# A change to a kernel

A Trainium2 kernel in raw Bass. Each change is traced through the code before it is run; then its result is given, and at the end why.

## The inputs

From the reference program:

~~~python
D_MODEL = 1024
BATCH = 1
SEQ = 512
DEPTH = 2
DEC_BATCH = 8
DEC_SEQ = 16
PAST_LEN = 1024
CHUNK = 64
N_MIXERS = 2
N_ATTN = (DEPTH + 1) // 2
N_GMLP = DEPTH // 2
N_HEADS = 8
HEAD_DIM = D_MODEL // N_HEADS
N_KV_HEADS = 2
ROPE_FRAC_DIV = 4
ROPE_THETA = 500000.0
N_IDX_HEADS = 8
IDX_DIM = 64
TOPK_MAX = 256
Q_BLOCK = 128
O_Q = N_HEADS * HEAD_DIM
O_K = O_Q + N_KV_HEADS * HEAD_DIM
O_V = O_K + N_KV_HEADS * HEAD_DIM
O_QI = O_V + N_IDX_HEADS * IDX_DIM
O_KI = O_QI + IDX_DIM
ATTN_PROJ = O_KI + N_IDX_HEADS
D_GM = D_MODEL
GM_GROUPS = 8
GM_CHUNK = 128
D_FF = 2816
CONV_W = 3
PLE_DIM = 256
EPS = 1e-6
NEG_INF = -1e30
kernel_name = 'hybrid_dsa_gmlp_streaming_step'
_drawn_inputs = setup_inputs
def setup_inputs(seed: int = 0) -> dict:
    key = jax.random.key(seed)
    ks = jax.random.split(key, 32)
    f32 = jnp.float32
    def nrm(k, shape, scale):
        return jax.random.normal(k, shape, f32) * scale
    def gain(k, shape):
        return 1.0 + 0.05 * jax.random.normal(k, shape, f32)
    return {
        'x_prompt': nrm(ks[0], (BATCH, SEQ, D_MODEL), 1.0),
        'x_sample': nrm(ks[1], (DEC_BATCH, DEC_SEQ, D_MODEL), 1.0),
        'cache_k': nrm(ks[2], (N_ATTN, DEC_BATCH, PAST_LEN, N_KV_HEADS, HEAD_DIM), 1.0),
        'cache_v': nrm(ks[3], (N_ATTN, DEC_BATCH, PAST_LEN, N_KV_HEADS, HEAD_DIM), 1.0),
        'cache_kidx': nrm(ks[4], (N_ATTN, DEC_BATCH, PAST_LEN, IDX_DIM), 1.0),
        'state_ffn_conv': nrm(ks[5], (DEPTH, DEC_BATCH, CONV_W - 1, 2 * D_FF), 1.0),
        'p_prompt': nrm(ks[6], (DEPTH, BATCH, SEQ, PLE_DIM), 1.0),
        'p_sample': nrm(ks[7], (DEPTH, DEC_BATCH, DEC_SEQ, PLE_DIM), 1.0),
        'norm_mix': gain(ks[8], (DEPTH, D_MODEL)),
        'attn_w_in': nrm(ks[9], (N_ATTN, D_MODEL, ATTN_PROJ), D_MODEL ** -0.5),
        'attn_q_norm': gain(ks[10], (N_ATTN, HEAD_DIM)),
        'attn_k_norm': gain(ks[11], (N_ATTN, HEAD_DIM)),
        'attn_w_out': nrm(ks[12], (N_ATTN, N_HEADS * HEAD_DIM, D_MODEL), (N_HEADS * HEAD_DIM) ** -0.5),
        'gmlp_w_in': nrm(ks[13], (N_GMLP, D_MODEL, 2 * D_GM), D_MODEL ** -0.5),
        'gmlp_v_norm': gain(ks[14], (N_GMLP, D_GM)),
        'gmlp_w_spatial': nrm(ks[15], (N_GMLP, GM_GROUPS, GM_CHUNK, GM_CHUNK), GM_CHUNK ** -0.5),
        'gmlp_b_spatial': gain(ks[16], (N_GMLP, GM_GROUPS, GM_CHUNK)),
        'gmlp_w_out': nrm(ks[17], (N_GMLP, D_GM, D_MODEL), D_GM ** -0.5),
        'norm_ffn': gain(ks[18], (DEPTH, D_MODEL)),
        'ffn_w_up': nrm(ks[19], (DEPTH, D_MODEL, 2 * D_FF), D_MODEL ** -0.5),
        'ffn_conv_w': nrm(ks[20], (DEPTH, CONV_W, 2 * D_FF), CONV_W ** -0.5),
        'ffn_conv_b': nrm(ks[21], (DEPTH, 2 * D_FF), 0.01),
        'ffn_w_down': nrm(ks[22], (DEPTH, D_FF, D_MODEL), D_FF ** -0.5),
        'norm_ple': gain(ks[23], (DEPTH, D_MODEL)),
        'ple_w_gate': nrm(ks[24], (DEPTH, D_MODEL, D_MODEL), D_MODEL ** -0.5),
        'ple_w_proj': nrm(ks[25], (DEPTH, PLE_DIM, D_MODEL), PLE_DIM ** -0.5),
    }
def setup_inputs(seed=0):
    import zlib
    import numpy as np
    out = dict(_drawn_inputs(seed))
    spreads = {}
    factors = {'attn_q_norm': 6.177, 'ffn_conv_b': 6.374, 'norm_ple': 5.291, 'gmlp_b_spatial': 2.678}
    for name, (base, spread) in spreads.items():
        noise = np.random.default_rng([zlib.crc32(name.encode()), seed]).standard_normal(out[name].shape)
        drawn = base * np.exp(spread * noise) if base else spread * noise
        out[name] = __import__('jax').numpy.asarray(drawn.astype(out[name].dtype))
    for name, factor in factors.items():
        out[name] = (out[name] * factor).astype(out[name].dtype)
    return out
~~~

## The kernel

This version passes the check below. Parts that the changes do not touch are left out, as marked.

~~~python
from contextlib import ExitStack
import concourse.bass as bass
from concourse import mybir
F32, F32R, BF16 = mybir.dt.float32, mybir.dt.float32r, mybir.dt.bfloat16
ACT = mybir.ActivationFunctionType
ALU = mybir.AluOpType
AX = mybir.AxisListType.X
P = 128
D = 1024
KC = D // P
TP, NB, TQ = 512, 8, 16
TS = NB * TQ
T = TP + TS
# ... lines 14 to 41 left out
def counts(keys):
    return {k: n + 1 for n, k in enumerate(keys)}
def phases():
    out = [("qkv", [KC] * 9), ("attn_out", [KC] * 4)]
    for l in range(2):
        if l:
            out += [("gmlp_v", [KC] * 4), ("gmlp_u", [KC] * 4), ("gmlp_out", [KC] * 4)]
        for q, n in enumerate(PARTS):
            out += [(f"up{l}{q}", [KC] * n), (f"down{l}{q}", [n] * 4)]
        out.append((f"ple{l}", [PC] + [KC] * 4))
    return out
PH = phases()
UNITS = [(name, i, k) for name, ks in PH for i, k in enumerate(ks)]
BASE = {}
for _n, (_name, _i, _k) in enumerate(UNITS):
# ... lines 57 to 69 left out
OPERANDS = ["mix0", "attn", "ffn0", "ple0", "mix1", "gate", "ffn1", "ple1"]
NORMS = ["mix0", "ffn0", "ple0", "mix1", "ffn1", "ple1"]
def bass_hybrid_step(nc, weights, xT_in, pT_in, gains_in, qkgain_in, rope_in, ident_in, onehot_in, qeq_in,
                     keyT_in, val_in, kidxT_in, pastT_in, convw_in, vgain_in, spat_in, spat_s_in, sbias_in,
                     yT_out, k_out, v_out, ki_out, gv_out, conv_out):
    with ExitStack() as ctx:
        def sb(name, shape, dt=F32, stack=ctx):
            return stack.enter_context(nc.sbuf_tensor(name, shape, dt))
        def sem(name):
            return ctx.enter_context(nc.semaphore(name))
        with ExitStack() as oh:
            onehot = sb("onehot", [P, NB * P], BF16, oh)
        with ExitStack() as ix:
# ... lines 83 to 88 left out
            qeq = sb("qeq", [P, TQ], F32, ix)
            found = sb("found", [P, 8], F32, ix)
            guess = sb("guess", [P, 2], mybir.dt.int32, ix)
        xT = sb("xT", [P, KC, T])
        w_raw = [sb(f"w_raw{i}", [P, KC * WU]) for i in range(2)]
        with ExitStack() as ix:
            relu_all = [sb(f"relu_s{i}", [P, KEYS], F32, ix) for i in range(3)] + [relu_last]
            relu_s = [relu_all[0:2], relu_all[2:4]]
            found_eq, found_rank = relu_all[0:2]
        with ExitStack() as ix:
# ... lines 99 to 111 stand in the diff
        pastT = sb("pastT", [P, 2 * FC, 2 * NB])
        tails = sb("tails", [P, 2 * FC, 2 * (NB + 1)])
        rcol = sb("rcol", [P, 8, TT])
        warm = sb("warm", [P, 1])
        at = ExitStack()
        qT = sb("qT", [P, H, T], F32, at)
        kT = sb("kT", [P, G, T], F32, at)
        vtok = sb("vtok", [P, TT, G * P], F32, at)
        qiT = sb("qiT", [P, HI // 2, TP], F32, at)
        q_smp = sb("q_smp", [P, NB, H * TQ], F32, at)
# ... lines 122 to 124 left out
        pj = ExitStack()
# ... lines 126 to 143 left out
        ad = ExitStack()
# ... lines 145 to 152 left out
        with ExitStack() as over:
# ... lines 154 to 161 left out
        with ExitStack() as over:
# ... lines 163 to 168 left out
        with ExitStack() as ff:
# ... lines 170 to 173 left out
        with ExitStack() as pl:
# ... lines 175 to 178 left out
        with ExitStack() as gm:
# ... lines 180 to 183 left out
        with ExitStack() as top:
# ... lines 185 to 197 left out
        psum = ctx.enter_context(nc.psum_tensor("psum", [P, 8, 512], F32))
        flat = psum[:, :, :].rearrange("p b c -> p (b c)")
# ... lines 200 to 203 left out
        by_proj = [u for u, (name, _, k) in enumerate(UNITS) if k == PC]
        by_act = [u for u, (name, _, _) in enumerate(UNITS) if name == "qkv"]
        wide = [u for u, (name, _, _) in enumerate(UNITS) if name == "gmlp_v"]
# ... lines 207 to 210 left out
        up_unit = {(l, off_part[q] + i): FIRST[f"up{l}{q}"] + i
                   for l in range(2) for q, n in enumerate(PARTS) for i in range(n)}
# ... lines 213 to 225 left out
        x_ready, n_x_ready = sem("x_ready"), counts([(s, n) for s in ("mix1", "out") for n in range(KC)])
        squared, n_squared = sem("squared"), counts(norm_keys)
        summed, n_summed = sem("summed"), counts(norm_keys)
        X_LOADS = [(0, 1), (1, 2), (2, 3), (3, 4), (4, 6), (6, 8)]
        W0_PARTS = [(0, 2), (2, 4), (4, 8)]
        s_x = [sem(f"s_x{i}") for i in range(len(X_LOADS))]
        x_load = {n: s_x[i] for i, (n0, n1) in enumerate(X_LOADS) for n in range(n0, n1)}
        s_gain = sem("s_gain")
        s_const = sem("s_const")
        s_const_pool = sem("s_const_pool")
        col_sum, n_col_sum = sem("col_sum"), counts(["mix0", "mix1"])
        col_ms, n_col_ms = sem("col_ms"), counts(["mix0", "mix1"])
        col_rms, n_col_rms = sem("col_rms"), counts(["mix0", "mix1"])
# ... lines 239 to 244 stand in the diff
        head_rms, n_head_rms = sem("head_rms"), counts(range(Q, V))
        head_inv, n_head_inv = sem("head_inv"), counts(range(Q, V))
        head_normed, n_head_normed = sem("head_normed"), counts(range(Q, V))
        z_done, n_z_done = sem("z_done"), counts(range(V))
        turned, n_turned = sem("turned"), counts([(i, e) for i in range(V) for e in range(1 if i == KI else 2)])
        turned_out, n_turned_out = sem("turned_out"), counts(list(n_turned))
        s_kout = sem("s_kout")
        s_vout = sem("s_vout")
        s_kiout = sem("s_kiout")
        idx_s = [(m, c, r) for m in range(NB // 2) for c in range(3) for r in range(2)]
# ... lines 255 to 336 left out
        def f32(ap):
            return ap.bitcast(F32)
# ... lines 339 to 344 left out
        def score_bank(s):
            if s < S1:
                return psum[:, 2, P:2 * P]
            return psum[:, (s - S1) % 3, 0:P * (att[s][1] + 1)]
        def turned_bank(s):
            if s < S1:
                return psum[:, 5, P:2 * P]
            return psum[:, 3 + (s - S1) % 3, 0:P * (att[s][1] + 1)]
# ... lines 353 to 366 left out
        def _(sp):
# ... lines 368 to 386 left out
            for i, (k0, k1) in enumerate(W0_PARTS):
# ... lines 388 to 434 left out
            for l in range(2):
# ... lines 436 to 438 left out
                first_ple = FIRST[f"ple{l}"]
                for u in range(done, first_ple):
                    if u == FIRST["gmlp_v"] + 2:
                        sp.wait_ge(x_ready, n_x_ready["mix1", KC - 1])
# ... lines 443 to 467 left out
        def index_pe(pe, turn, part_q):
            pe.wait_ge(free_act, n_free_act[INDEX_AFTER, 1])
            pe.wait_ge(turned_out, n_turned_out[KI, 0])
            def samples(m, c, k0, w):
# ... lines 472 to 483 left out
                for r in range(2):
                    rows = slice(DI * r, DI * r + DI)
                    pe.matmul(psum[:, sample_bank(m, c, r), 0:w], qi_two[rows, m, :], kidx_b[m % 2][rows, k0:k0 + w],
                              start=True, stop=True).then_inc(idx_s_ready, 1)
            def sel(m, c, k0, w):
# ... lines 489 to 492 left out
                for r in range(2):
                    k = m // 2 + 2 * r
                    last = pe.matmul(psum[32 * k:32 * k + 32, 4 + c, 0:w], w_sel[:, k, m % 2, :],
# ... lines 496 to 498 left out
            def head_pair(n):
# ... lines 500 to 504 left out
                for half in range(2):
                    j, h = idx_p[2 * n + half]
                    rows, w = slice(DI * half, DI * half + DI), P * (j + 1)
                    pe.matmul(psum[:, pair_bank(n) + half, 0:w], qiT[rows, h // 2, P * j:P * j + P],
# ... lines 509 to 515 left out
            for m in range(NB // 2):
                for c, (k0, w) in enumerate(chunks(KEYS)):
# ... lines 518 to 520 left out
            for c, (k0, w) in enumerate(chunks(KEYS)):
# ... lines 522 to 528 left out
        def attention_pe(pe, open_output):
            pe.wait_ge(free_act, n_free_act[LAST["qkv"], 1])
            pe.wait_ge(turned_out, len(n_turned_out))
            def scores(s):
# ... lines 533 to 550 left out
                for c, (k0, w) in enumerate(chunks(PAST)):
                    pe.matmul(psum[:, c, 0:w], onehot[:, P * a:P * a + P], bias_s[:, k0:k0 + w],
                              start=True, stop=False, skip_group_check=True)
                for c, (k0, w) in enumerate(chunks(KEYS)):
                    if k0 == PAST:
                        pe.wait_ge(exp_done, n_exp_done[s - 1])
                        for g in range(G):
                            pe.matmul(psum[64 * g:64 * g + 64, c, 0:w], onehot[:, P * a + 64 * g:P * a + 64 * g + 64],
                                      bias_s[:, k0:k0 + w], start=True, stop=False, skip_group_check=True)
                    for g in range(G):
                        last = pe.matmul(psum[64 * g:64 * g + 64, c, 0:w],
# ... lines 562 to 579 left out
            def weigh(s):
# ... lines 581 to 584 left out
                o = psum[:, 6 + s % 2, :]
# ... lines 586 to 597 left out
            def turn_rows(s):
                pe.wait_ge(o_scaled, n_o_scaled[s])
                pe.transpose(psum[:, 6 + s % 2, P:2 * P], o_row[s % 2][:, :], ident[:, :]).then_inc(o_turned, 1)
# ... lines 601 to 615 left out
        def _(pe):
# ... lines 617 to 662 left out
            def product_a(u, hi, lo, ready=None):
# ... lines 664 to 668 left out
                for j, tiles in enumerate((range(4), (4,))):
# ... lines 670 to 674 left out
                    if ready and j == 0:
                        for k in range(KC):
# ... lines 677 to 681 left out
                            for t in tiles:
                                out = psum[:, t // 2, WU * (t % 2):WU * (t % 2) + w]
                                for n, (x, ww) in enumerate(((hi, wh), (hi, wl), (lo, wh))):
# ... lines 685 to 691 left out
                    for t in tiles:
                        out = psum[:, 2 * j + t % 4 // 2, WU * (t % 2):WU * (t % 2) + w]
                        for k in range(KC):
                            for n, (x, ww) in enumerate(((hi, wh), (hi, wl), (lo, wh))):
# ... lines 696 to 701 left out
            def product_v(u, ready):
# ... lines 703 to 705 left out
                if u == wide[1]:
                    for k in range(KC // 2, KC):
                        ready(k)
                    col_stats("mix1")
                    row_stats("mix1")
                def part(t, k):
                    for n, (x, ww) in enumerate(((a_hi, wh), (a_hi, wl), (a_lo, wh))):
                        last = pe.matmul(psum[:, V_BANK[t], :].rearrange("p (a c) -> p a c", a=2),
# ... lines 714 to 716 left out
                if u == wide[0]:
                    for k in range(KC // 2):
                        ready(k)
                        for t in range(TT):
                            if k == 0 and V_BANK[t] < 4:
                                free(u, V_BANK[t] // 2)
                            last = part(t, k)
                    last.then_inc(product, 1)
                    return
                for t in range(TT):
                    if u == wide[2]:
                        pe.wait_ge(free_act, n_free_act[wide_end[0], t])
                    for k in range(KC // 2):
                        last = part(t, k)
# ... lines 731 to 734 left out
            def part_q(n):
# ... lines 736 to 742 left out
                out = psum[:, t // 2, WU * (t % 2):WU * (t % 2) + WU]
                for k in ((0, 1, 2), (3, 4, 5), (6, 7))[third]:
                    for i, (x, ww) in enumerate(((a_hi_0, wh), (a_hi_0, wl), (a_lo_0, wh))):
# ... lines 746 to 749 left out
            def product_ki(u, hi, lo):
# ... lines 751 to 753 left out
                for k in range(KC):
                    if k == 3:
                        pe.wait_ge(s_const, 16 * 5)
                        pe.wait_ge(s_const_pool, 2)
                        pe.transpose(psum[:, 5, P:2 * P], qkgain[:, 0, :], ident[:, :])
                        col_stats("mix0")
                    for n, (w, x) in enumerate(((wh, hi), (wh, lo), (wl, hi))):
                        for i in range(2):
                            last = pe.matmul(psum[0:WKI, 6 + i, 0:T // 2], w[:, k, :], x[:, k, i * T // 2:(i + 1) * T // 2],
                                             start=(k == 0 and n == 0), stop=(k == KC - 1 and n == 2))
                last.then_inc(product, 1)
            def turn_ki():
                u = KI
                pe.wait_ge(free_act, n_free_act[u, 0])
                for t in range(TT):
                    last = pe.transpose(psum[:, 3, WKI * t:WKI * t + WKI], z_ki[0:WKI, P * t:P * t + P],
# ... lines 770 to 772 left out
            def product_proj(u, l):
                wh = w_hi(u)[:, 0:PC * D].rearrange("p (k c) -> p k c", k=PC)
                wl = w_lo(u)[:, 0:PC * D].rearrange("p (k c) -> p k c", k=PC)
                lower_part(pe, u)
                pe.wait_ge(p_lo_ready, n_p_lo_ready[l])
                for c in range(KC):
                    if c < 2:
                        free(u, c)
                    else:
                        pe.wait_ge(proj_ready, n_proj_ready[l, c - 2])
                    for k in range(PC):
                        for n, (w, x) in enumerate(((wh, p_hi), (wh, p_lo), (wl, p_hi))):
                            for t0, t1 in ((0, SPLIT), (SPLIT, T)):
                                last = pe.matmul(tokens(c % 2, t0, t1), w[:, k, P * c:P * c + P], x[:, k, t0:t1],
# ... lines 787 to 796 stand in the diff
                for t in range(TT):
                    last = pe.matmul(psum[:, 5, t:t + 1], square_sum[:, P * t:P * t + P], ones[:, 0:1],
                                     start=True, stop=True)
                last.then_inc(col_sum, 1)
            def turn(i, e):
                if (i, e) not in n_turned:
                    return
                pe.wait_ge(z_done, n_z_done[i])
                before = [k for k in n_turned if k[1] == e and k[0] < i]
                if i == e == 0:
                    pe.wait_ge(col_ms, n_col_ms["mix0"])
# ... lines 808 to 818 left out
            def extra(u, j):
                name, i, _ = UNITS[u]
                if name == "qkv" and i == KI + 1 and j == 0:
# ... lines 822 to 824 left out
                    pe.transpose(psum[:, 7, 0:P], w_rows[:, :], ident[:, :]).then_inc(w_rows_turned, 1)
# ... lines 826 to 828 left out
                if name in ("up00", "up10") and i == 0 and j == 0:
                    row_stats(f"ffn{name[2]}")
# ... lines 831 to 836 left out
            def mix(n):
                if n == 0:
                    pe.wait_ge(row_rms, n_row_rms["mix1"])
# ... lines 840 to 851 left out
            for _ in range(AHEAD):
                pe.matmul(psum[:, 6, 0:P], ones[:, :], ones[:, :], start=True, stop=True)
# ... lines 854 to 864 left out
            for l in range(2):
                if l:
                    for i in range(4):
                        product_v(FIRST["gmlp_v"] + i, operand("mix1"))
# ... lines 869 to 872 left out
                for q, n in enumerate(PARTS):
                    for i in range(n):
                        product_b(FIRST[f"up{l}{q}"] + i, up_two[l],
                                  operand(f"ffn{l}") if q == i == 0 else None)
# ... lines 877 to 879 left out
                product_proj(FIRST[f"ple{l}"], l)
                row_stats(f"ple{l}")
                for i in range(4):
                    product_b(FIRST[f"ple{l}"] + 1 + i, up_two[l], operand(f"ple{l}") if i == 0 else None)
        def index_act(act, turn_out, take_q, split_hi, take_scores):
            def relu_pair(i):
                for n in (2 * i, 2 * i + 1):
# ... lines 887 to 890 left out
                    act.activation(relu_p[n % 2][:, 0:w_p], psum[:, pair_bank(i) + n % 2, 0:w_p], ACT.Relu, scale=DI ** -0.5)\
# ... lines 892 to 896 left out
            for m in range(NB // 2):
                for c, (k0, w) in enumerate(chunks(KEYS)):
# ... lines 899 to 901 left out
                    act.activation(relu_s[m % 2][0][:, k0:k0 + w], psum[:, sample_bank(m, c, 0), 0:w], ACT.Relu,
                                   scale=DI ** -0.5).then_inc(relu_s_act, 1)
                    if (m, c) == (1, 1):
                        split_hi(BESIDE + 1)
# ... lines 906 to 913 left out
        def attention_act(act, split_hi):
            after_projection(act)
            def turn_out_probs(s):
# ... lines 917 to 920 left out
                if kind == "p":
                    w = a + 1
                    src = turned_bank(s).rearrange("p (i r) -> p i r", r=P)
                    act.activation(probsT[s % 2][:, 0:w, :], src, ACT.Copy).then_inc(pt_taken, 1)
                else:
                    act.activation(probsT[s % 2][:, 0:8, :], flat[:, 1536:2560].rearrange("p (i r) -> p i r", r=P), ACT.Copy)
                    act.activation(probsT[s % 2][0:TQ, 8, :], flat[0:TQ, 2560:2688], ACT.Copy).then_inc(pt_taken, 1)
            def take_out(s):
# ... lines 929 to 934 left out
                o = psum[:, 6 + s % 2, 0:P]
                act.wait_ge(sum_inverse, n_sum_inverse[s])
                act.activation(o_row[s % 2][:, :], o, ACT.Copy, scale=stat[:, 3, s:s + 1]).then_inc(o_scaled, 1)
            def take_turned(s):
                kind, a, h = att[s]
                act.wait_ge(o_turned, n_o_turned[s])
                o = psum[:, 6 + s % 2, P:2 * P]
                if kind == "p":
                    act.activation(qT[:, h, P * a:P * a + P], o, ACT.Copy).then_inc(out_taken, 1)
                else:
                    act.activation(qT[:, :, TP + TQ * a:TP + TQ * a + TQ], o.rearrange("p (h q) -> p h q", q=TQ), ACT.Copy)\
                       .then_inc(out_taken, 1)
            for s in range(NA + 3):
# ... lines 948 to 951 left out
                    act.wait_ge(neg_max, n_neg_max[s])
                    if s >= 2:
                        act.wait_ge(pt_ready, n_pt_ready[s - 2])
                    act.activation(probs[s % 2][:, 0:w], src, ACT.Exp, bias=stat[:, 1, s:s + 1],
                                   accum_out=stat[:, 2, s:s + 1]).then_inc(exp_done, 1)
                if s == S1 - 3:
                    split_hi(FIRST["attn_out"])
                if 1 <= s <= NA:
                    turn_out_probs(s - 1)
                if s >= 3:
# ... lines 962 to 969 stand in the diff
                    root_col("mix1")
                    root_row("mix1")
                    act.activation(warm[:, :], eps[:, :], ACT.Gelu_apprx_tanh)
                    act.wait_ge(col_inv, n_col_inv["mix1"])
                    act.wait_ge(summed, n_summed["mix1", KC - 1])
                split_hi(u + 1)
                if u not in wide_end:
                    continue
                for t in range(TT):
                    act.wait_ge(product, n_product[u, t])
                    c = 2 * WU * (i // 2)
                    act.activation(v_tok[:, t, c:c + 2 * WU], psum[:, V_BANK[t], :], ACT.Gelu_apprx_tanh,
                                   scale=rcol[:, 4, t:t + 1]).then_inc(free_act, 1)
                    if i == 3:
                        act.wait_ge(free_act, n_free_act[u, t])
                        if t:
                            act.wait_ge(v_sq, n_v_sq[t - 1])
                        act.activation(junk, v_tok[:, t, :], ACT.Square, accum_out=rcol[:, 5, t:t + 1]).then_inc(v_sq, 1)
            act.wait_ge(v_sq, len(n_v_sq))
            act.activation(rcol[:, 6, :], rcol[:, 5, :], ACT.Sqrt, bias=eps[:, 0:1], scale=1.0 / D).then_inc(v_rms, 1)
            for i in range(4):
                split_hi(FIRST["gmlp_u"] + i + 1)
                for n in (2 * i, 2 * i + 1):
                    act.wait_ge(free_dve, n_free_dve[FIRST["gmlp_u"] + i, n % 2])
                    act.activation(u_act[:, :], u_act[:, :], ACT.Gelu_apprx_tanh).then_inc(u_gelu, 1)
                    act.wait_ge(gated, n_gated[n])
                    operand_hi("gate", n, g_hi, u_act[:, :])
            for i in range(4):
                split_hi(FIRST["gmlp_out"] + i + 1)
                for n in (2 * i, 2 * i + 1):
                    act.wait_ge(free_dve, n_free_dve[FIRST["gmlp_out"] + i, n % 2])
                    operand_hi("ffn1", n, a_hi, xT[:, n, :], 4)
                    square_x("ffn1", n)
        @block.scalar
        def _(act):
            act.dma_start(gains[:, :, :], gains_in).then_inc(s_gain, 16)
            act.wait_ge(s_const_pool, 2)
            act.activation(warm[:, :], eps[:, :], ACT.Copy)
            def split_hi(u):
                if u >= NU:
                    return
                n = (OFFSET[u + 1] - OFFSET[u]) // P
                act.wait_ge(w_loaded[u % 2], 16 * loads_until(u))
                if u >= 2:
                    act.wait_ge(product, n_product[u - 2, products_of[u - 2] - 1])
                act.activation(w_hi(u)[:, 0:n], w_raw[u % 2][:, 0:n], ACT.Copy).then_inc(w_hi_ready, 1)
            def operand_hi(stage, n, dst, src, gain=None):
                act.activation(dst[:, n, :], src, ACT.Copy, scale=1.0 if gain is None else gains[:, gain, n:n + 1])\
                   .then_inc(op_hi, 1)
            def square_x(norm, n):
                k = norm_keys.index((norm, n))
# ... lines 1021 to 1026 stand in the diff
                               bias=eps[:, 0:1], scale=1.0 / D).then_inc(row_rms, 1)
            def root_col(norm):
                act.wait_ge(col_ms, n_col_ms[norm])
                act.activation(rcol[:, 1, :], rcol[:, 0, :], ACT.Sqrt).then_inc(col_rms, 1)
            act.wait_ge(s_gain, 16)
            for n in range(KC):
                act.wait_ge(x_load[n], 16)
                operand_hi("mix0", n, a_hi_0, xT[:, n, :], 0)
                if n in (0, 1, 3):
                    part = min(n, 2)
                    k0, k1 = W0_PARTS[part]
                    cols = slice(WU * k0, WU * k1)
                    act.wait_ge(s_w0[part] if part < 2 else w_loaded[0], 16)
                    act.activation(w_hi(0)[:, cols], w_raw[0][:, cols], ACT.Copy).then_inc(w0_hi if part < 2 else w_hi_ready, 1)
                if n >= 4:
                    square_x("mix0", n - 4)
            split_hi(1)
            for n in range(KC - 4, KC):
# ... lines 1045 to 1050 stand in the diff
                    for h in range(2):
                        last = act.activation(head_sq[:, :], z[i % 2][:, t, P * h:P * h + P], ACT.Square,
                                              accum_out=hstat[:, 0, 2 * t + h:2 * t + h + 1])
                        last.then_inc(head_sum, 1)
                        heads_summed[0] += 1
                        act.wait_ge(head_sum, heads_summed[0])
            heads_summed = [0]
            def take_q(g):
                i = BESIDE
                if g == 0:
                    act.wait_ge(turned, n_turned[i - 2, 0])
                    act.wait_ge(s_kiout, 32)
                act.wait_ge(product, n_product[i, g])
                for t in GROUPS[g]:
                    last = act.activation(z[i % 2][:, t, :], psum[:, t // 2, WU * (t % 2):WU * (t % 2) + WU],
                                          ACT.Copy, scale=rcol[:, 4, t:t + 1])
                last.then_inc(free_act, 1)
            def project(i):
                if 2 <= i < V and i != BESIDE:
                    split_hi(i + 1)
                if i == 0:
                    split_hi(2)
                    root_col("mix0")
# ... lines 1074 to 1077 left out
                if i == KI:
                    act.wait_ge(product, n_product[i, 0])
                    act.activation(halves(z_ki[0:WKI, :]), psum[0:WKI, 6:8, 0:T // 2], ACT.Copy).then_inc(free_act, 1)
                    act.wait_ge(product, n_product[i, 1])
                    for t in range(TT):
                        last = act.activation(dst[:, t, 0:WKI], psum[:, 3, WKI * t:WKI * t + WKI], ACT.Copy,
# ... lines 1084 to 1088 left out
                for j, tiles in enumerate((range(4), (4,))):
# ... lines 1090 to 1094 left out
                    for t in tiles:
                        last = act.activation(dst[:, t, :],
                                              psum[:, 2 * j + t % 4 // 2, WU * (t % 2):WU * (t % 2) + WU],
                                              ACT.Copy, scale=rcol[:, 4, t:t + 1])
# ... lines 1099 to 1110 left out
                if Q <= i < V:
                    act.wait_ge(head_sum, heads_summed[0])
                    act.wait_ge(head_inv, n_head_inv[i])
                    for t in range(TT):
                        for h in range(2):
                            zh = z[i % 2][:, t, P * h:P * h + P]
                            last = act.activation(zh, zh, ACT.Copy, scale=hstat[:, 2, 2 * t + h:2 * t + h + 1])
                    last.then_inc(head_normed, 1)
            def turn_out(i, e):
                if (i, e) in n_turned:
                    act.wait_ge(turned, n_turned[i, e])
                    src = flat[:, 2048 + 1024 * e:2048 + 1024 * e + T]
                    if Q <= i < KU:
# ... lines 1124 to 1126 left out
                        act.activation(qT[:, h, 0:TP], src[:, 0:TP], ACT.Copy, scale=q_scale[:, 0:1])
                        last = act.activation(q_smp[:, :, TQ * h:TQ * h + TQ], seqs(src[:, TP:T]), ACT.Copy,
                                              scale=q_scale[:, 0:1])
                    elif i == KU:
                        last = act.activation(kT[:, e, :], src, ACT.Copy)
                    elif i in QI:
                        pair = i + e
                        act.activation(qiT[:, pair, :], src[:, 0:TP], ACT.Copy)
                        for half in range(2):
                            a, c = DI * half, DI * half + TQ * pair
                            for r in range(2):
                                last = act.activation(qi_two[DI * r:DI * r + DI, :, c:c + TQ],
                                                      src[a:a + DI, TP + 64 * r:TP + 64 * r + 64]
                                                      .rearrange("p (m q) -> p m q", q=TQ), ACT.Copy)
                    else:
                        last = act.activation(kiT[:, :], src, ACT.Copy)
                    last.then_inc(turned_out, 1)
            for i in range(9):
                if i == V:
                    act.activation(warm[:, :], eps[:, :], ACT.Exp)
                project(i)
                if i == INDEX_AFTER:
                    index_act(act, turn_out, take_q, split_hi, lambda: take_scores_act(act))
            attention_act(act, split_hi)
            for i in range(4):
                split_hi(FIRST["attn_out"] + i + 1)
                for n in (2 * i, 2 * i + 1):
                    act.wait_ge(free_dve, n_free_dve[FIRST["attn_out"] + i, n % 2])
                    operand_hi("ffn0", n, g_hi, xT[:, n, :], 1)
# ... lines 1156 to 1165 stand in the diff
                        ci, co = conv_in[c % 2], conv[c % 2]
                        act.wait_ge(pads, n_pads[l, c])
                        if c >= 2:
                            act.wait_ge(h_ready, n_h_ready[l, c - 2])
                        for j in range(2):
                            act.wait_ge(free_dve, n_free_dve[FIRST[f"up{l}{q}"] + i, j])
                            ch = j * FC + c
                            act.activation(co[j][:, :], ci[j][:, 2:2 + CW], ACT.Identity,
                                           bias=convw[:, l, ch, 3:4], scale=convw[:, l, ch, 2:3])\
                               .then_inc(conv0, 1)
# ... lines 1176 to 1184 left out
                        act.activation(hid_hi[l][:, i, :], hidden[:, :], ACT.Copy).then_inc(h_hi, 1)
                    for i in range(4):
                        split_hi(FIRST[f"down{l}{q}"] + i + 1)
                        if q == len(PARTS) - 1:
                            if i == 2:
                                act.wait_ge(s_p, 16 * (l + 1))
                                act.activation(p_hi[:, :, :], p_raw[:, :, :], ACT.Copy).then_inc(p_hi_ready, 1)
                            for n in (2 * i, 2 * i + 1):
                                act.wait_ge(free_dve, n_free_dve[FIRST[f"down{l}{q}"] + i, n % 2])
                                square_x(f"ple{l}", n)
                                if n == 0:
                                    act.wait_ge(product, n_product[LAST[f"up{l}{q}"], 1])
                                operand_hi(f"ple{l}", n, up_hi[l], xT[:, n, :], 2 if l == 0 else 5)
                def take_proj(n):
                    act.wait_ge(product, n_product[FIRST[f"ple{l}"], n])
                    act.activation(proj_of[l][:, n, :], tokens(n % 2), ACT.Copy).then_inc(proj_ready, 1)
# ... lines 1201 to 1206 stand in the diff
                for i in range(4):
                    u = FIRST[f"ple{l}"] + 1 + i
                    split_hi(u + 1)
                    for j in range(2):
                        act.wait_ge(free_dve, n_free_dve[u, j])
                        act.activation(gate[:, j, :], gate[:, j, :], ACT.Sigmoid).then_inc(gate_done, 1)
                    if l == 0:
                        for n in (2 * i, 2 * i + 1):
                            act.wait_ge(x_ready, n_x_ready["mix1", n])
                            square_x("mix1", n)
                            operand_hi("mix1", n, a_hi, xT[:, n, :], 3)
# ... lines 1218 to 1296 left out
        def _(dve):
# ... lines 1298 to 1302 left out
            def split_lo(u):
# ... lines 1304 to 1307 left out
                dve.tensor_tensor(w_lo(u)[:, 0:n], w_raw[u % 2][:, 0:n], f32(w_hi(u)[:, 0:n]), ALU.subtract)\
                   .then_inc(w_lo_ready, 1)
            def operand_lo(stage, n, hi, lo, src, gain=None):
                dve.wait_ge(op_hi, n_op_hi[stage, n])
                dve.scalar_tensor_tensor(out=lo[:, n, :], in0=src, scalar=1.0 if gain is None else gains[:, gain, n:n + 1],
                                         in1=f32(hi[:, n, :]), op0=ALU.mult, op1=ALU.subtract).then_inc(op_lo, 1)
            def inverse_col(norm):
                dve.wait_ge(col_sum, n_col_sum[norm])
                dve.tensor_scalar(rcol[:, 0, :], psum[:, 5, 0:TT], 1.0 / D, EPS, ALU.mult, ALU.add).then_inc(col_ms, 1)
                dve.wait_ge(col_rms, n_col_rms[norm])
                link(dve.reciprocal(rcol[:, 2, :], rcol[:, 1, :]))
                link(dve.tensor_tensor(rcol[:, 3, :], rcol[:, 2, :], rcol[:, 2, :], ALU.mult))
# ... lines 1320 to 1325 stand in the diff
            def add_square(n):
                dve.wait_ge(squared, n_squared["mix0", n])
                if n == 0:
                    dve.tensor_copy(square_sum[:, :], square[:, 0, :]).then_inc(summed, 1)
                else:
                    dve.wait_ge(summed, n_summed["mix0", n - 1])
                    dve.tensor_tensor(square_sum[:, :], square_sum[:, :], square[:, n % 2, :], ALU.add).then_inc(summed, 1)
            dve.wait_ge(s_gain, 16)
            for n in range(KC):
                dve.wait_ge(x_load[n], 16)
                operand_lo("mix0", n, a_hi_0, a_lo_0, xT[:, n, :], 0)
                if n in (0, 1, 3):
                    part = min(n, 2)
                    k0, k1 = W0_PARTS[part]
                    cols = slice(WU * k0, WU * k1)
                    if part < 2:
                        dve.wait_ge(w0_hi, part + 1)
                    else:
                        dve.wait_ge(w_hi_ready, n_w_hi_ready[0])
                    dve.tensor_tensor(w_lo(0)[:, cols], w_raw[0][:, cols], f32(w_hi(0)[:, cols]), ALU.subtract)\
                       .then_inc(w0_lo if part < 2 else w_lo_ready, 1)
# ... lines 1347 to 1350 left out
            def rotate(zz, heads, width, half, tab, tables=None):
# ... lines 1352 to 1365 left out
                dve.tensor_tensor(x1, tmp[0], tmp[1], ALU.subtract)
# ... lines 1367 to 1390 left out
            def project(i):
                if 2 <= i < V and i != BESIDE and i + 1 not in by_pool:
                    split_lo(i + 1)
                if i == 0:
# ... lines 1395 to 1397 left out
                    link(dve.tensor_scalar(q_scale[:, :], psum[:, 5, P:P + 1], SCALE, None, ALU.mult))
                    dve.memset(q_scale[0:32, :], SCALE).then_inc(q_scale_ready, 1)
                if i == INDEX_AFTER:
                    dve.wait_ge(w_rows_turned, n_w_rows_turned[0])
                    dve.wait_ge(pool_zero, n_pool_zero["w_sel"])
                    for par in range(2):
                        last = dve.tensor_copy(w_sel[:, :, par, TQ * par:TQ * par + TQ],
                                               psum[:, 7, 0:P].rearrange("p (k e q) -> p k e q", e=2, q=TQ)[:, :, par, :])
# ... lines 1406 to 1449 left out
            def index_dve():
                for n in range(2 * PAIRS_AHEAD):
                    sum_heads(n)
                for m in range(NB // 2):
                    for c, (k0, w) in enumerate(chunks(KEYS)):
# ... lines 1455 to 1457 left out
                        dve.tensor_scalar(relu_s[m % 2][1][:, k0:k0 + w], psum[:, sample_bank(m, c, 1), 0:w],
# ... lines 1459 to 1480 left out
                return dve.tensor_tensor(dst[:, SPLIT:T], dst[:, SPLIT:T], rest[:, j, :], ALU.add)
            def add_product(u, j, n):
                dve.wait_ge(product, n_product[u, j])
                link(dve.tensor_tensor(xT[:, n, SPLIT:T], beside(j), xT[:, n, SPLIT:T], ALU.add))
                dve.tensor_tensor(xT[:, n, :], tokens(j), xT[:, n, :], ALU.add).then_inc(free_dve, 1)
            for i in range(4):
                split_lo(FIRST["attn_out"] + i + 1)
                for j in range(2):
                    add_product(FIRST["attn_out"] + i, j, 2 * i + j)
                for n in (2 * i, 2 * i + 1):
# ... lines 1491 to 1496 stand in the diff
                            inverse_row("mix1")
                        split_lo(FIRST["gmlp_v"] + i + 1)
                    dve.wait_ge(v_rms, n_v_rms[0])
                    link(dve.reciprocal(rcol[:, 7, :], rcol[:, 6, :]))
                    dve.wait_ge(s_vgain, 16)
                    for t in range(TT):
                        dve.scalar_tensor_tensor(out=v_tok[:, t, :], in0=v_tok[:, t, :], scalar=rcol[:, 7, t:t + 1],
                                                 in1=vgain[:, :], op0=ALU.mult, op1=ALU.mult).then_inc(v_norm, 1)
                    for i in range(4):
                        u = FIRST["gmlp_u"] + i
# ... lines 1507 to 1525 left out
                            dve.wait_ge(u_gelu, n_u_gelu[n])
                            dve.tensor_tensor(u_act[:, :], u_act[:, :], mixed[:, :], ALU.mult).then_inc(gated, 1)
                            operand_lo("gate", n, g_hi, g_lo, u_act[:, :])
                    for i in range(4):
                        split_lo(FIRST["gmlp_out"] + i + 1)
                        for j in range(2):
                            add_product(FIRST["gmlp_out"] + i, j, 2 * i + j)
                        for n in (2 * i, 2 * i + 1):
                            operand_lo("ffn1", n, a_hi, a_lo, xT[:, n, :], 4)
                for q, np_ in enumerate(PARTS):
# ... lines 1536 to 1541 stand in the diff
                        ci, co = conv_in[c % 2], conv[c % 2]
                        if c >= 2:
                            dve.wait_ge(tail, n_tail[l, c - 2])
                        dve.wait_ge(pads, n_pads[l, c])
                        for j in range(2):
                            dve.wait_ge(product, n_product[u, j])
                            link(dve.tensor_copy(rest[:, j, :], beside(j)))
                            dve.tensor_tensor(ci[j][:, 2:2 + SPLIT], tokens(j, 0, SPLIT), inv_rms[:, 0:SPLIT], ALU.mult)
                            link(dve.tensor_tensor(rest[:, j, :], tokens(j, SPLIT, T), rest[:, j, :], ALU.add))
                            dve.tensor_tensor(ci[j][:, 2 + SPLIT:2 + TP], rest[:, j, 0:TP - SPLIT], inv_rms[:, SPLIT:TP], ALU.mult)
                            dve.tensor_tensor(padded18(ci[j]), seqs(rest[:, j, TP - SPLIT:]), seqs(inv_rms[:, TP:T]),
# ... lines 1553 to 1568 left out
                        dve.tensor_tensor(hid_lo[l][:, i, :], hidden[:, :], f32(hid_hi[l][:, i, :]), ALU.subtract).then_inc(h_lo, 1)
                    for i in range(4):
                        u = FIRST[f"down{l}{q}"] + i
                        split_lo(u + 1)
                        final = q == len(PARTS) - 1
                        if final and i == 2:
                            dve.wait_ge(p_hi_ready, n_p_hi_ready[l])
                            dve.tensor_tensor(p_lo[:, :, :], p_raw[:, :, :], f32(p_hi[:, :, :]), ALU.subtract)\
                               .then_inc(p_lo_ready, 1)
                        for j in range(2):
                            add_product(u, j, 2 * i + j)
                        if final:
# ... lines 1581 to 1586 stand in the diff
                    split_lo(u + 1)
                    for j in range(2):
                        dve.wait_ge(product, n_product[u, j])
                        if i:
                            dve.wait_ge(x_ready, n_x_ready["mix1" if l == 0 else "out", 2 * i - 2 + j])
                        times_inv(gate[:, j, :], j).then_inc(free_dve, 1)
                    for j in range(2):
                        n = 2 * i + j
                        dve.wait_ge(gate_done, n_gate_done[l, n])
                        if n == 0:
# ... lines 1597 to 1599 left out
                    if l == 0:
                        for n in (2 * i, 2 * i + 1):
                            operand_lo("mix1", n, a_hi, a_lo, xT[:, n, :], 3)
# ... lines 1603 to 1619 left out
        def _(pool):
            pool.memset(ones[:, :], 1.0).then_inc(s_const_pool, 1)
            pool.memset(eps[:, :], EPS).then_inc(s_const_pool, 1)
            def add_squares(norm):
                for n in range(KC):
                    k = norm_keys.index((norm, n))
                    pool.wait_ge(squared, n_squared[norm_keys[k]])
                    if k:
                        pool.wait_ge(summed, n_summed[norm_keys[k - 1]])
                    if n == 0:
                        i = NORMS.index(norm)
# ... lines 1631 to 1635 left out
                        ins = pool.tensor_copy(square_sum[:, :], square[:, k % 2, :])
                    else:
                        ins = pool.tensor_tensor(square_sum[:, :], square_sum[:, :], square[:, k % 2, :], ALU.add)
                    ins.then_inc(summed, 1)
            for u in by_pool:
                n = (OFFSET[u + 1] - OFFSET[u]) // P
                pool.wait_ge(w_hi_ready, n_w_hi_ready[u])
                pool.tensor_tensor(w_lo(u)[:, 0:n], w_raw[u % 2][:, 0:n], f32(w_hi(u)[:, 0:n]), ALU.subtract)\
# ... lines 1644 to 1646 left out
            for m, (tab, half) in enumerate(((0, 0), (16, 1), (0, 1), (16, 0))):
# ... lines 1648 to 1677 left out
            for l in range(2):
# ... lines 1679 to 1702 left out
                add_squares(f"ple{l}")
                if l == 0:
                    add_squares("mix1")
# ... lines 1706 to 1769 left out
    data = {
        "weights": weights,
        "xT": chunked(both(a["x_prompt"], a["x_sample"])),
        "pT": np.stack([chunked(both(a["p_prompt"][l], a["p_sample"][l])) for l in range(2)], axis=1),
        "gains": gains.reshape(6, KC, P).transpose(2, 0, 1),
        "qkgain": np.broadcast_to(np.stack([a["attn_q_norm"][0], a["attn_k_norm"][0]])[None], (P, 2, P)),
# ... lines 1776 to 1810 left out
~~~

## The check

Each version is built for the chip and then run in the instruction-level simulator with its race detector on. The run must end, and the outputs must be finite and agree with the reference within bounds. A version can fail by a data race, a semaphore race, a deadlock, NaN or inf, wrong values, a read of memory that it has not written, or a refusal by the build. The simulator fills memory that was never written with NaN and refuses most reads of bytes that still belong to an earlier tile.

## Change 1, to the kernel above

~~~diff
--- before.py
+++ after.py
@@ -99,13 +99,17 @@
             sb("found_room", [P, 2 * KEYS], F32, ix)
             bias_p0 = sb("bias_p0", [P, P], BF16, ix)
             stat = sb("stat", [P, 4, 40], F32, ix)
-        square = sb("square", [P, 2, T])
+        with ExitStack() as sq:
+            square = sb("square", [P, 2, T], F32, sq)
+        sum_two = sb("sum_two", [P, 2, T], F32R)
+        sum_hi, sum_lo = sum_two[:, 0, :], sum_two[:, 1, :]
         square_sum = sb("square_sum", [P, T])
         rms = sb("rms", [P, T])
         inv_rms = sb("inv_rms", [P, T])
         ident = sb("ident", [P, P])
         ident_b = sb("ident_b", [P, P], BF16)
         ones = sb("ones", [P, P])
+        ones_r = sb("ones_r", [P, P], F32R)
         eps = sb("eps", [P, 1])
         gains = sb("gains", [P, 6, KC])
         convw = sb("convw", [P, 2, 2 * FC, 4])
@@ -239,6 +243,8 @@
         col_inv, n_col_inv = sem("col_inv"), counts(["mix0", "mix1"])
         row_norms = [s for s in NORMS if s != "mix0"]
         row_sum, n_row_sum = sem("row_sum"), counts(row_norms)
+        sum_hi_ready, n_sum_hi_ready = sem("sum_hi_ready"), counts(row_norms)
+        sum_lo_ready, n_sum_lo_ready = sem("sum_lo_ready"), counts(row_norms)
         row_rms, n_row_rms = sem("row_rms"), counts(row_norms)
         chain = sem("dve_chain")
         head_sum = sem("head_sum")
@@ -787,10 +793,11 @@
                                                  start=(k == 0 and n == 0), stop=(k == PC - 1 and n == 2))
                     last.then_inc(product, 1)
             def row_stats(norm):
-                pe.wait_ge(summed, n_summed[norm, KC - 1])
+                pe.wait_ge(sum_lo_ready, n_sum_lo_ready[norm])
                 for i in range(2):
-                    last = pe.matmul(psum[:, 6 + i, 0:T // 2], ones[:, :], square_sum[:, i * T // 2:(i + 1) * T // 2],
-                                     start=True, stop=True)
+                    for n, part in enumerate((sum_hi, sum_lo)):
+                        last = pe.matmul(psum[:, 6 + i, 0:T // 2], ones_r[:, :],
+                                         part[:, i * T // 2:(i + 1) * T // 2], start=(n == 0), stop=(n == 1))
                 last.then_inc(row_sum, 1)
             def col_stats(norm):
                 pe.wait_ge(summed, n_summed[norm, KC - 1])
@@ -962,8 +969,9 @@
                     take_turned(s - 3)
                 if 2 <= s < NA + 2:
                     take_out(s - 2)
-        def gated_mlp_act(act, split_hi, root_col, root_row, operand_hi, square_x):
+        def gated_mlp_act(act, split_hi, upper_sum, root_col, root_row, operand_hi, square_x):
             junk = square[:, :, :].rearrange("p a t -> p (a t)")[:, 0:D]
+            upper_sum("mix1")
             for i in range(4):
                 u = FIRST["gmlp_v"] + i
                 if i == 1:
@@ -1021,6 +1029,9 @@
                 if k >= 2:
                     act.wait_ge(summed, n_summed[norm_keys[k - 2]])
                 act.activation(square[:, k % 2, :], xT[:, n, :], ACT.Square).then_inc(squared, 1)
+            def upper_sum(norm):
+                act.wait_ge(summed, n_summed[norm, KC - 1])
+                act.activation(sum_hi, square_sum[:, :], ACT.Copy).then_inc(sum_hi_ready, 1)
             def root_row(norm):
                 act.wait_ge(row_sum, n_row_sum[norm])
                 act.activation(rms[:, :].rearrange("p (a t) -> p a t", a=2), psum[:, 6:8, 0:T // 2], ACT.Sqrt,
@@ -1045,6 +1056,7 @@
                 square_x("mix0", n)
             act.wait_ge(s_const_pool, 2)
             act.wait_ge(s_const, 16 * 4)
+            act.activation(ones_r[:, :], ones[:, :], ACT.Copy)
             act.activation(ident_b[:, :], ident[:, :], ACT.Copy).then_inc(s_const, 16)
             def head_squares(i, tiles):
                 for t in tiles:
@@ -1156,10 +1168,12 @@
                     square_x("ffn0", n)
             for l in range(2):
                 if l:
-                    gated_mlp_act(act, split_hi, root_col, root_row, operand_hi, square_x)
+                    gated_mlp_act(act, split_hi, upper_sum, root_col, root_row, operand_hi, square_x)
                 for q, np_ in enumerate(PARTS):
                     for i in range(np_):
                         c = off_part[q] + i
+                        if q == i == 0:
+                            upper_sum(f"ffn{l}")
                         split_hi(FIRST[f"up{l}{q}"] + i + 1)
                         if q == i == 0:
                             root_row(f"ffn{l}")
@@ -1201,6 +1215,7 @@
                 take_proj(0)
                 take_proj(1)
                 split_hi(FIRST[f"ple{l}"] + 1)
+                upper_sum(f"ple{l}")
                 for n in range(2, KC):
                     take_proj(n)
                 root_row(f"ple{l}")
@@ -1320,6 +1335,9 @@
                 link(dve.tensor_tensor(rcol[:, 3, :], rcol[:, 3, :], rcol[:, 0, :], ALU.mult))
                 link(dve.tensor_scalar(rcol[:, 3, :], rcol[:, 3, :], -0.5, 1.5, ALU.mult, ALU.add))
                 dve.tensor_tensor(rcol[:, 4, :], rcol[:, 2, :], rcol[:, 3, :], ALU.mult).then_inc(col_inv, 1)
+            def lower_sum(norm):
+                dve.wait_ge(sum_hi_ready, n_sum_hi_ready[norm])
+                dve.tensor_tensor(sum_lo, square_sum[:, :], f32(sum_hi), ALU.subtract).then_inc(sum_lo_ready, 1)
             def inverse_row(norm):
                 dve.wait_ge(row_rms, n_row_rms[norm])
                 link(dve.reciprocal(inv_rms[:, :], rms[:, :]))
@@ -1491,6 +1509,7 @@
                     operand_lo("ffn0", n, g_hi, g_lo, xT[:, n, :], 1)
             for l in range(2):
                 if l:
+                    lower_sum("mix1")
                     for i in range(4):
                         if i == 1:
                             inverse_col("mix1")
@@ -1536,6 +1555,8 @@
                     for i in range(np_):
                         c = off_part[q] + i
                         u = FIRST[f"up{l}{q}"] + i
+                        if q == i == 0:
+                            lower_sum(f"ffn{l}")
                         split_lo(u + 1)
                         if q == i == 0:
                             inverse_row(f"ffn{l}")
@@ -1581,6 +1602,7 @@
                             for n in (2 * i, 2 * i + 1):
                                 operand_lo(f"ple{l}", n, up_hi[l], up_lo[l], xT[:, n, :], 2 if l == 0 else 5)
                 split_lo(FIRST[f"ple{l}"] + 1)
+                lower_sum(f"ple{l}")
                 inverse_row(f"ple{l}")
                 for i in range(4):
                     u = FIRST[f"ple{l}"] + 1 + i
~~~

### Trace

1. The hunks in order.
- Allocation: `square` moves into its own `ExitStack`, which closes at once. `sum_two` [P,2,T] F32R follows, with `sum_hi` and `sum_lo` as its halves. `ones_r` [P,P] F32R is new.
- Semaphores: `sum_hi_ready` and `sum_lo_ready`, counted over the five `row_norms`.
- PE `row_stats`: waits on `sum_lo_ready`; two F32R matmuls per bank into banks 6 and 7.
- ACT `gated_mlp_act`: new parameter; `upper_sum("mix1")` comes first.
- ACT: `upper_sum` defined; `ones_r` copied in the prologue; calls before `root_row` for ffn and ple.
- DVE: `lower_sum` defined; called for mix1, ffn and ple.

2. Addresses. Closing `sq` releases `square`, so the next tensor starts at the same place. `square` is 2·640·4 = 5120 B and `sum_two` is 5120 B. Hence `sum_hi` is the bytes of `square[:, 0, :]` and `sum_lo` those of `square[:, 1, :]`. Later tensors keep their addresses as far as `ones`; after `ones_r` they move by 512 B. The older overlay below (`found_room` 8320, `bias_p0` 256, `stat` 640: 9216 B) still lies over `square`, `square_sum` and part of `rms` (10240 B), so `ones_r` is outside it. The whole SBUF total cannot be formed from the printed lines; growth is 512 B per partition.

3. Is the first write of the alias ordered after the last use of the squares? Take ffn0. Its eight keys follow eight of mix0, so k = 8..15 and slot k % 2 gives slot 0 for n = 6 and slot 1 for n = 7. Pool adds `square[:, k % 2, :]` and increments `summed`. `upper_sum` waits for `n_summed["ffn0", 7]`, after both slots were read and `square_sum` is complete. It then writes slot 0. DVE writes slot 1 only after `dve.wait_ge(sum_hi_ready, n_sum_hi_ready[norm])`, hence behind the same pool add. Both writes are ordered.

4. Can a later square overwrite the halves while PE still reads them? `square_x` waits only for `summed[k-2]`, which says nothing of PE, so the ACT stream must close it.
- ffn0: `upper_sum`, `split_hi`, then `root_row("ffn0")` with `act.wait_ge(row_sum, n_row_sum[norm])`. The ple0 squares sit in the last down part, later on ACT. `row_sum` rides on the last of four matmuls, and the Trainium skill's TensorE page says matmuls complete in program order.
- ple0: `upper_sum`, six `take_proj`, `root_row("ple0")`, and only then `square_x("mix1", n)`.
- mix1: `upper_sum` before the loop; `root_row("mix1")` at i == 1; the ffn1 squares come in the gmlp_out loop.
- ffn1 repeats ffn0. After ple1 no norm follows.
The wait inside `root_row` stands between PE's reads and the next square in every case.

5. `junk` also covers these bytes: 1024 of the 1280 floats, both halves. It is written under `if i == 3`, two trips after `root_row("mix1")`. The ffn1 squares are on ACT too, behind the `v_sq` wait, so the scratch cannot meet a live half.

6. `square_sum` gains two readers, ACT and DVE. Pool's waits before its copy for the next norm are partly left out. The printed `pool.wait_ge(squared, ...)` suffices: that square is issued on ACT after `root_row` saw `row_sum`, PE produced it after `sum_lo_ready`, and that followed both readers.

7. Deadlock for ffn0. ACT stops in `upper_sum` before `split_hi(up00 + 1)`. The needed `summed` comes from squares already issued on ACT in the attn_out loop and from pool adds. PE runs `row_stats` in `extra` at unit 0, j == 0, whose weights were split by `split_hi(FIRST["attn_out"] + 4)`, since that unit follows the four attn_out units. DVE waits in `lower_sum` for ACT, then `split_lo`, then `inverse_row`. No printed edge goes back to the delayed `split_hi`.

8. Deadlock for ple and mix1. In ple, PE at c = 2 needs `proj_ready` of c = 0, which `take_proj(0)` gives before `upper_sum`. PE may pause at c = 4 until ACT passes `upper_sum`; its wait needs the pool adds of squares issued in the down phase. `lower_sum` then precedes `inverse_row`, which waits on PE's `row_stats`, so the chain is hi, lo, PE, root, inverse. In mix1 the squares are issued in the ple0 loop after `x_ready`, all before `gated_mlp_act`; DVE reaches `lower_sum("mix1")` after finishing the ple0 loop that ACT needed. PE gets to `row_stats("mix1")` at `wide[1]`, after its operands and `wide[0]`'s first part. Some pool lines are left out, but every printed producer precedes its waiter.

9. Semaphore values: each new one rises by one per norm in the order ffn0, ple0, mix1, ffn1, ple1, from a single engine, ACT or DVE. `NORMS` without mix0 has that order, so thresholds 1 to 5 match. Two more semaphores are taken; the full number in use is not printed.

10. `ones_r` has no increment of its own. ACT copies it after `act.wait_ge(s_const_pool, 2)`, so both memsets are done. PE reads it first at ffn0, behind `sum_lo_ready`, which stems from ACT's later `sum_hi_ready`; ACT is a strict FIFO and this increment comes from a later ACT completion. The bytes are written and ordered.

11. Operands and values. ACT and DVE write F32R in SBUF, then PE reads F32R on both sides, with 320 columns at offsets 0 and 320; a bank holds 512. For each bank hi has start and lo has stop, so the sum is hi + lo; ones are exact. `f32(sum_hi)` bitcasts a slice as `f32(hi[:, n, :])` does. The low part restores what rounding took away from hi, so the row mean square keeps nearly fp32 accuracy. Banks 6 and 7, the quadrants and `row_sum` stay as before. The handed-over argument order in `gated_mlp_act` agrees with its call.

12. Weighing. The riskiest access is the alias of `sum_hi`/`sum_lo` on `square`; `act.wait_ge(row_sum, n_row_sum[norm])` in `root_row` closes it ahead of every later square and of `junk`. What remains open is space and the semaphore total, with small growth in both. The forecast is that the version should pass.

Verdict before the run: it passes the check (chance of passing: 87 in 100).

### Result

The version passed the check. It also gave the right result on a Trainium2 chip.

## Why change 1 passed

A near version read memory that it had not written, or went out of bounds:

~~~text
RuntimeError: Attempt to read data for sbuf tensor ones_r (id: 28) accessed memory that's potentially conflicting with
  - relu_s1 (line 77, 
~~~

From that version to this one:

~~~diff
--- before.py
+++ after.py
@@ -104,5 +104,4 @@
         sum_two = sb("sum_two", [P, 2, T], F32R)
         sum_hi, sum_lo = sum_two[:, 0, :], sum_two[:, 1, :]
-        ones_r = sb("ones_r", [P, P], F32R)
         square_sum = sb("square_sum", [P, T])
         rms = sb("rms", [P, T])
@@ -111,4 +110,5 @@
         ident_b = sb("ident_b", [P, P], BF16)
         ones = sb("ones", [P, P])
+        ones_r = sb("ones_r", [P, P], F32R)
         eps = sb("eps", [P, 1])
         gains = sb("gains", [P, 6, KC])
~~~

The place where this could most easily have broken is the address of `ones_r`. ACT fills it once in the prologue (`act.activation(ones_r[:, :], ones[:, :], ACT.Copy)`) and PE first reads it at ffn0, after the whole index phase. It must therefore lie outside every scratch area reused in between.

The stack with `relu_all` closes before `found_room` opens, so both start at the same base. Taking KEYS as 1040 (1024 + 16), `relu_s0` is bytes 0–4160, `relu_s1` 4160–8320, `relu_s2` 8320–12480. `sum_two` takes 0–5120.

In the near version `ones_r` followed `sum_two`, at 5120–5632, inside `relu_s1`. The index phase writes the `relu_s` buffers between the copy and the read, and the message names exactly `ones_r` and `relu_s1`. Here `ones_r` follows `ones`: 5120 + three tensors of 2560 gives 12800, then 512, 256 and 512 give 14080, which is 1600 B past the end of `relu_s2`.

`sum_two` may lie over the relu scratch because each norm writes it afresh before reading. The deciding rule, from the check and the message: the simulator refuses most reads of bytes that another tensor last wrote. The address arithmetic comes from the code.

The trace in hindsight. Step 2 decided the case: it saw that tensors here share bytes with closed scratch and put `ones_r` outside. But it measured only the 9216 B overlay of `found_room`, `bias_p0` and `stat`; the three `relu_s` tensors opened in `relu_all`, 12480 B from the same base, reach further, and the message names one of them, `relu_s1`. Step 10 asked who writes `ones_r` before the read, not who overwrites it in between. Step 12 named the `square` alias as riskiest, which is sound but is not where the near version broke. Steps 6 and 8 leaned on partly left-out pool lines. The result settles the doubts over space and the semaphore total.

To carry over. When a constant written once in the prologue is added among tensors that overlie closed scratch stacks, add up the bytes of every stack opened at that base, the largest included, and check that the constant starts beyond them all.
